# Gated mixer, gated FFN and two latent-attention layers over 256 tokens

A Trainium2 kernel in raw Bass, and a series of changes to it. Each change is traced through the code, then its result is given.

`stream` walks a list of `Group` objects and records one weight product each on the TensorE, with activations and weights held as high and low float32r halves and sums kept in one of two PSUM pairs, `pm[0]` and `pm[1]`. Each group's `fin` is a generator that `pump` steps once after every k, so evacuations, transposes and attention work are recorded between the matmuls. A `Halves` object keeps, in `ready`, a token per feature tile; `stream` records the matmul for k only once `k in g.act.ready`, and the matmul waits on that token. `Queues.put` turns tokens into semaphore waits and gives each recorded call one increment, on the instruction that the call returns; these waits are what orders the engines. When the last group of layer 0 has been recorded, `renews` empties `xT3.ready`, `yT.ready`, `qlT.ready` and `kvT.ready`, so layer 1 must wait for its own tiles in the same buffers.

## The inputs

The reference program's inputs, by name, type and shape:

~~~text
x: float32 [1, 256, 2048]
norm_mix_pre: float32 [1, 2048]
w_in: float32 [1, 2048, 11280]
w_gate_up: float32 [1, 16, 1024]
b_gate: float32 [1, 1024]
w_pool: float32 [1, 4, 256, 256]
pool_scale: float32 [1, 1024]
gla_norm: float32 [1, 512]
w_branch_a: float32 [1, 1024, 2048]
w_branch_b: float32 [1, 2048, 2048]
b_branch_gates: float32 [1, 2, 2048]
w_out: float32 [1, 2048, 2048]
norm_mix_post: float32 [1, 2048]
norm_ffn_pre: float32 [1, 2048]
w_ffn_gate: float32 [1, 2048, 5632]
w_ffn_up: float32 [1, 2048, 5632]
w_ffn_down: float32 [1, 5632, 2048]
norm_ffn_post: float32 [1, 2048]
mem_2: float32 [1, 256, 2048]
positions_2: int32 [1, 256]
pre_norm_g_2: float32 [2, 2048]
w_in_2: float32 [2, 2048, 4928]
q_norm_g_2: float32 [2, 512]
w_uq_2: float32 [2, 512, 1536]
kv_norm_g_2: float32 [2, 256]
w_ukv_2: float32 [2, 256, 2048]
conv_w_2: float32 [2, 3, 512]
mem_norm_g_2: float32 [2, 2048]
w_mk_2: float32 [2, 2048, 512]
w_mv_2: float32 [2, 2048, 512]
w_o_2: float32 [2, 2048, 2048]
post_norm_g_2: float32 [2, 2048]
~~~

## The kernel

This version passes the check below. Parts that the changes do not touch are left out, as marked.

~~~python
from contextlib import ExitStack
import numpy as np
import concourse.bass as bass
from concourse import mybir
F32 = mybir.dt.float32
F32R = mybir.dt.float32r
I32 = mybir.dt.int32
ACT = mybir.ActivationFunctionType
ALU = mybir.AluOpType
AX = mybir.AxisListType
T = 256
DM = 2048
KD = DM // 128
DFF = 5632
EPS = 1e-6
NRAW, NSPLIT, AHEAD = 6, 4, 3
LEVELS = (32, 16, 8, 4, 2, 1)
TWO_PI = 6.283185307179586
C_ID, C_M, C_MASK, C_DEC, C_INV = 0, 128, 128 + 896, 128 + 2 * 896, 256 + 2 * 896
C_END = C_INV + 32
GAINS = {}
_at = 0
for _n, _w in (("mix_pre", 16), ("ffn_pre", 16), ("pre0", 16), ("pre1", 16), ("mem0", 16), ("mem1", 16),
               ("q0", 4), ("q1", 4), ("kv0", 2), ("kv1", 2), ("gla", 4), ("pool", 8), ("conv0", 12), ("conv1", 12)):
    GAINS[_n] = (_at, _w)
    _at += _w
G_END = _at
# ... lines 28 to 42 left out
    c[:, C_INV:C_INV + 32] = inv.astype(np.float32)
    pm = np.zeros((256, 4, 256), np.float64)
    for g, w in enumerate((2, 4, 8, 16)):
        for t in range(256):
            lo = max(t + 1 - w, 0)
            pm[lo:t + 1, g, t] = 1.0 / (t + 1 - lo)
            pm[t, g, t] -= 1.0
    pool = pm.astype(np.float32).reshape(2, 128, 1024).transpose(1, 0, 2).reshape(128, 2048)
    return c, np.ascontiguousarray(pool)
class Queues:
    def __init__(self, nc, ctx):
        self.nc, self.ctx = nc, ctx
        self.engines = {"sync": nc.sync, "gpsimd": nc.gpsimd, "scalar": nc.scalar, "vector": nc.vector,
                        "tensor": nc.tensor}
        self.sems, self.count = {}, {}
        self.waited = {e: {} for e in self.engines}
    def sem(self, name):
        if name not in self.sems:
            self.sems[name] = self.ctx.enter_context(self.nc.semaphore(name))
            self.count[name] = 0
        return self.sems[name]
    def put(self, engine, stage, fn, waits, by=1):
        sem = self.sem(stage)
        need = {}
        for w in waits:
            if w is not None:
                need[w[0]] = max(need.get(w[0], 0), w[1])
        for name, value in need.items():
            if self.waited[engine].get(name, 0) < value:
                self.waited[engine][name] = value
                self.engines[engine].wait_ge(self.sems[name], value)
        self.count[stage] += by
        fn(self.engines[engine]).then_inc(sem, by)
        return stage, self.count[stage]
    def pe(self, fn, *waits, stage="pe_bg"):
        return self.put("tensor", stage, fn, waits)
    def dve(self, fn, *waits, stage="dve_bg"):
        return self.put("vector", stage, fn, waits)
    def act(self, fn, *waits, stage="act_bg"):
        return self.put("scalar", stage, fn, waits)
    def pool(self, fn, *waits, stage="pool"):
        return self.put("gpsimd", stage, fn, waits)
    def dma(self, stage, out, in_, *waits):
        return self.put("sync", stage, lambda e: e.dma_start(out, in_), waits, by=16)
class Halves:
    def __init__(self, h, l):
        self.h, self.l, self.ready, self.read = h, l, {}, None
class Group:
    def __init__(self, act, cols, kts, per, fin, gain=None):
        self.act, self.cols, self.kts, self.per, self.fin, self.gain = act, cols, kts, per, fin, gain
        self.n = sum(w for _, w in cols)
        self.renews = ()
def chain(*gens):
    for g in gens:
        yield from g
def build(nc, a, cst, cpool, gains, out):
    with ExitStack() as ctx:
        q = Queues(nc, ctx)
        base = 1152
        def at(name, shape, off, dt=F32):
            return nc.alloc_sbuf_tensor_at(name, shape, dt, offset=base + int(off * 1024))
        ident = at("ident", [128, 128], 0)
        gain = at("gain", [128, G_END], 0.5)
        st = at("st", [128, 256], 1.5)
        junk = at("junk", [128, 512], 2.5)
        cM = at("cM", [128, 896], 4.5)
        cMask = at("cMask", [128, 7, 128], 8)
# ... lines 110 to 113 left out
        RA, RB, RC = 68, 100, 132
        def halves(name, nk, off_h, off_l):
            return Halves(at(name + "h", [128, nk, T], off_h, F32R), at(name + "l", [128, nk, T], off_l, F32R))
        pm = [ctx.enter_context(nc.psum_tensor(f"pm{i}", [128, 2, 512], F32)) for i in range(2)]
        pb = {i: ctx.enter_context(nc.psum_tensor(f"pb{i}", [128, 512], F32)) for i in (4, 5, 6, 7)}
        pm_free = [(), ()]
        bank_free = {4: (), 5: (), 6: (), 7: ()}
        busy = set()
# ... lines 122 to 132 left out
        def stat(n):
            cols[0] += n
            return st[:, cols[0] - n:cols[0]]
        gens = []
        def spawn(g):
            gens.append(g)
        def pump():
            for g in list(gens):
                try:
                    next(g)
                except StopIteration:
                    gens.remove(g)
# ... lines 145 to 153 left out
        t_c = [q.dma("d_c0", ident[:, :], cst[:, C_ID:C_ID + 128])]
        def split(ps_view, dst, kt0, n, gname, gi, toks):
            if gname is None:
                h = q.act(lambda e: e.activation(dst.h[:, kt0:kt0 + n, :], ps_view, ACT.Copy), *toks, stage="act_h")
# ... lines 158 to 167 left out
            return l
        def transposes(src, toks, nft, dst, kt0, gname=None, gi=0, free=(), after=None):
            pending = None
            def evacuate(p):
                b, i, n, t = p
                view = pb[b][:, 0:n * T].rearrange("p (n t) -> p n t", t=T)
                l = split(view, dst, kt0 + i, n, gname, gi + i, (t, *free))
                release(b, l)
                for j in range(n):
                    dst.ready[kt0 + i + j] = l
            for i in range(0, nft, 2):
                n = min(2, nft - i)
                while (b := acquire(6, 7)) is None:
                    if pending:
                        evacuate(pending)
                        pending = None
                    yield
                def run(e, i=i, n=n, b=b):
                    for j in range(n):
                        for half in range(2):
                            o = j * T + half * 128
                            ins = e.transpose(pb[b][:, o:o + 128], src(i + j, half), ident[:, :])
                    return ins
                t = q.pe(run, t_c[0], *bank_free[b], *toks(i), *(toks(i + 1) if n == 2 else ()), stage="pe_t")
                if pending:
                    evacuate(pending)
                pending = (b, i, n, t)
                if after is not None:
                    after(t)
                yield
            evacuate(pending)
        def copy_transposed(src, toks, nft, dst, put, free=(), after=None):
            for i in range(0, nft, 2):
                n = min(2, nft - i)
# ... lines 202 to 216 left out
                yield
        def rstd(parts, n, toks, into):
            width = parts[1]
            s = parts[0]
# ... lines 221 to 229 left out
        junk_t = [None]
        def squares(src, ssout, *toks):
            n = 1
            for d in src.shape[1:]:
# ... lines 234 to 271 left out
        def stream(groups):
# ... lines 273 to 275 left out
            for j in range(NRAW):
                load(j)
            n, pair = 0, 0
            for g in groups:
                until(lambda: pm_free[pair] is not None)
                acc, free = pm[pair], pm_free[pair]
                pm_free[pair] = None
                first, last = g.kts[0], g.kts[-1]
                for i in range(0, len(g.kts), g.per):
# ... lines 285 to 288 left out
                    for m, k in enumerate(kts):
                        until(lambda: k in g.act.ready)
                        def run(e, k=k, m=m, h=h, l=l):
                            s = slice(m * g.n, (m + 1) * g.n)
# ... lines 293 to 296 left out
                                e.matmul(o, g.act.h[:, k, t], l[:, s], start=False, stop=False)
                                ins = e.matmul(o, g.act.l[:, k, t], h[:, s], start=False, stop=(k == last))
                            return ins
                        tok = q.pe(run, split_done[n], g.act.ready[k], *free, stage="pe_w")
                        free = ()
                        pump()
                    pe_done.append(tok)
                    n += 1
                g.act.read = tok
                for act in g.renews:
                    act.ready.clear()
                def finish(g=g, acc=acc, tok=tok, pair=pair):
                    def free_now(*toks):
                        pm_free[pair] = toks
                    yield from g.fin(acc, tok, free_now)
                spawn(finish())
                pair = 1 - pair
            while gens:
                pump()
        x_in = a["x"].rearrange("b (h p) d -> p (b h) d", p=128)
        X0 = at("x0", [128, 2, DM], RC)
        t_x = [q.dma(f"d_x{h}", X0[:, h, :], x_in[:, h, :]) for h in range(2)]
        t_gain = q.dma("d_g", gain[:, :], gains)
        t_M = q.dma("d_cm", cM[:, :], cst[:, C_M:C_M + 896])
        t_M = q.dma("d_cm", cMask[:, :, :].rearrange("p a b -> p (a b)"), cst[:, C_MASK:C_MASK + 896])
        t_M = q.dma("d_cm", cDec[:, :], cst[:, C_DEC:C_DEC + 128])
        neg_half = stat(2)
        t_nh = q.pool(lambda e: e.memset(neg_half, -0.5))
        hT = halves("hT", 16, RA, RA + 16)
        rs1 = stat(2)
        ss1 = stat(8)
        def start():
            toks = []
            g = transposes(lambda ft, half: X0[:, half, ft * 128:(ft + 1) * 128], lambda ft: t_x, 16, hT, 0,
                           "mix_pre", after=lambda t: done.update(x0T=t))
            for i, _ in enumerate(g):
                if i < 8:
                    half, c = i // 4, i % 4
                    toks.append(squares(X0[:, half, c * 512:(c + 1) * 512], ss1[:, half * 4 + c:half * 4 + c + 1], *t_x))
                yield
            done["x0sq"] = toks[-1]
            done["rs1"] = rstd((ss1, DM), 4, toks, rs1)
        spawn(start())
        w_in = a["w_in"][0]
        o_p, o_q, o_k, o_v, o_g, o_r, o_gl = 0, 1024, 2048, 3072, 5120, 5136, 7184
# ... lines 342 to 344 left out
        wpool = at("wpool", [128, 8, T], RC + 24)
        t_pm = q.dma("d_pm", poolM[:, :, :, :].rearrange("p a g t -> p (a g t)"), cpool)
        t_wp = q.dma("d_wp", wpool[:, :, :], a["w_pool"][0].rearrange("g (c p) d -> p (g c) d", p=128))
        paT = halves("paT", 8, RC + 32, RC + 40)
        p_tok = {}
        def fin_p(c):
            def fin(acc, tok, free_now):
# ... lines 352 to 362 left out
                for i in range(2):
                    ft0 = 4 * c + 2 * i
                    while (b := acquire(4, 5)) is None:
                        yield
                    def run(e, ft0=ft0, b=b):
# ... lines 368 to 446 left out
        HV = [at(f"hv{h}", [128, 2, 512], RC + 8 * h) for h in range(4)]
        HQ = [at(f"hq{h}", [128, 2, T], RC + 8 * h + 4) for h in range(4)]
        HK = [at(f"hk{h}", [128, 2, T], RC + 8 * h + 6) for h in range(4)]
        oTp = [halves(f"oT{h}", 4, RC + 8 * h, RC + 8 * h + 4) for h in range(4)]
        class Heads:
            read = None
            ready = {}
            class part:
                def __init__(self, which):
                    self.which = which
                def __getitem__(self, i):
# ... lines 458 to 460 left out
        oT = Heads()
        oT.ready = {}
        STG = [at(f"stg{i}", [128, 2, 512], 180 + 4 * i) for i in range(2)]
        G2 = [at(f"g2{i}", [128, 2, 512], 200.5 + 4 * i) for i in range(2)]
# ... lines 465 to 467 left out
        AT = at("AT", [128, 2, 128], 192)
        TMP = at("TMP", [128, 7, 128], 193)
        ktm = [at(f"ktm{i}", [128, 2, T], 208.5 + 2 * i) for i in range(2)]
        kexp = at("kexp", [128, 2, T], 212.5)
        E = at("E", [128, 2, 7, T], RB + 16)
        eg = at("eg", [128, 2, 4], 220)
        ktm_free = [None, None]
        hin = {}
        def take4():
            for i in range(4):
                if ring4_free[i] is not None:
                    f = ring4_free[i]
                    ring4_free[i] = None
                    return i, f
            return None
        def fin_qk(h):
            def fin(acc, tok, free_now):
                while done["head"] < h - 2 or (s := take4()) is None:
                    yield
                i, f = s
                S = ring4[i]
                for half in range(2):
                    t = q.act(lambda e, half=half: e.activation(S[:, half, :], acc[:, half, :], ACT.Copy,
                                                                scale=rs1[:, half:half + 1]), tok, done["rs1"], *f)
                free_now(t)
                tk = q.dve(lambda e: e.tensor_copy(ktm[h % 2][:, :, :], S[:, :, 256:512]), t, ktm_free[h % 2])
                hin[h, "ktm"] = tk
                w = (done["x0T"], done["x0sq"], done["pool_pe"])
                last = []
                def put(ft, c, tr):
                    hin[h, "q" if ft < 2 else "k"] = c
                    last.append(tr)
                yield from copy_transposed(lambda ft, half: S[:, half, ft * 128:(ft + 1) * 128], (t,), 4,
                                           lambda i, n: (HQ if i == 0 else HK)[h][:, :, :], put, free=w)
                ring4_free[s[0]] = (tk, last[-1])
            return fin
        def fin_v(h):
            def fin(acc, tok, free_now):
                for half in range(2):
                    t = q.act(lambda e, half=half: e.activation(HV[h][:, half, :], acc[:, half, :], ACT.Copy,
                                                                scale=rs1[:, half:half + 1]), tok, done["rs1"],
                              done["x0T"], done["x0sq"], done["pool_pe"])
                free_now(t)
                hin[h, "v"] = t
                yield
                spawn(head(h))
            return fin
        rsil = {}
        def fin_r(h):
            def fin(acc, tok, free_now):
                while (s := take4()) is None:
                    yield
                i, f = s
                for half in range(2):
                    t = q.act(lambda e, half=half: e.activation(ring4[i][:, half, :], acc[:, half, :], ACT.Silu,
                                                                scale=rs1[:, half:half + 1]), tok, *f)
                free_now(t)
                rsil[h] = (i, t)
                yield
            return fin
        done["head"] = -1
        done["e_free"] = ()
        done["S_free"] = None
        def head(h):
            while done["head"] != h - 1 or "la" not in done or (4 in busy) or (5 in busy):
                yield
            busy.update((4, 5))
            Q, K, V = HQ[h], HK[h], HV[h]
# ... lines 536 to 612 left out
            R = ring4[ri]
# ... lines 614 to 673 left out
        BI = [at(f"bi{i}", [128, 512], 196.5 + 2 * i) for i in range(2)]
# ... lines 675 to 678 left out
        def fin_gate(c, br):
            i = bi_n[0] % 2
            bi_n[0] += 1
            def fin(acc, tok, free_now):
                bt = q.dma(f"d_bi{i}", BI[i][:, :], b_br[br:br + 1, c * 512:(c + 1) * 512].broadcast_to([128, 512]),
                           bi_free[i])
                while (s := take4()) is None:
                    yield
                r, f = s
                G = ring4[r]
                for half in range(2):
                    t = q.dve(lambda e, half=half: e.scalar_tensor_tensor(
                        G[:, half, :], acc[:, half, :], rs1[:, half:half + 1], BI[i][:, :], ALU.mult, ALU.add), tok, bt, *f)
                bi_free[i] = t
                free_now(t)
                yield
                t = q.act(lambda e: e.activation(G[:, :, :], G[:, :, :], ACT.Sigmoid), t)
                gate_in[c, br] = (r, t)
                yield
            return fin
        def fin_branch(c, br):
            def fin(acc, tok, free_now):
                while (c, br) not in gate_in:
                    yield
                r, tg = gate_in[c, br]
                G = ring4[r]
                t = q.dve(lambda e: e.tensor_tensor(G[:, :, :], acc[:, :, :], G[:, :, :], ALU.mult), tok, tg)
                free_now(t)
                if br == 0:
                    done["ga", c] = t
                    return
                yield
                r0, _ = gate_in[c, 0]
                G0 = ring4[r0]
                t = q.dve(lambda e: e.tensor_tensor(G0[:, :, :], G0[:, :, :], G[:, :, :], ALU.add), t, done["ga", c])
                ring4_free[r] = (t,)
                lastt = []
                yield
                yield from transposes(lambda ft, half: G0[:, half, ft * 128:(ft + 1) * 128], lambda ft: (t,), 4, mixT,
                                      4 * c, free=(done["gla_end"],), after=lastt.append)
                ring4_free[r0] = (lastt[-1],)
                done["mix", c] = lastt[-1]
            return fin
        X = at("X", [128, 2, DM], RC)
        WO = at("WO", [128, 2, DM], RC + 16)
        BC = at("BC", [128, DM], RC + 32)
        MEM = at("MEM", [128, 2, DM], RC + 40)
# ... lines 726 to 730 left out
            def fin(acc, tok, free_now):
                w = []
                for half in range(2):
                    w.append(squares(acc[:, half, :], ssq[:, half * 4 + c:half * 4 + c + 1], tok))
                cs = slice(c * 512, (c + 1) * 512)
                for half in range(2):
                    t = q.dve(lambda e, half=half: e.tensor_tensor(WOt[:, half, cs], acc[:, half, :], BCt[:, cs], ALU.mult),
                              *w, bct(), *[p() for p in prior])
                free_now(t)
                done[tag, c] = (t, w[-1])
                yield
            return fin
        def residual(tag, WOt, Xt, ssq, xt, dstT, gname, sq_next, rs_next, free, out_dma=False):
# ... lines 744 to 746 left out
            tr = rstd((ssq, DM), 4, [done[tag, 3][1]], r)
            txs = {}
            sq = []
            def add(c):
                cs = slice(c * 512, (c + 1) * 512)
                for half in range(2):
                    txs[c, half] = q.dve(lambda e, half=half: e.scalar_tensor_tensor(
                        Xt[:, half, cs], WOt[:, half, cs], r[:, half:half + 1], Xt[:, half, cs], ALU.mult, ALU.add),
                        tr, done[tag, c][0], xt())
            if out_dma:
                o = out.rearrange("b (h p) d -> p (b h) d", p=128)
                for c in range(4):
                    add(c)
                    for half in range(2):
                        done["out"] = q.dma("d_out", o[:, half, c * 512:(c + 1) * 512],
                                            Xt[:, half, c * 512:(c + 1) * 512], txs[c, half])
                return
            lastt = []
            add(0)
            for c in range(4):
                if c < 3:
                    add(c + 1)
                yield from transposes(lambda ft, half: Xt[:, half, (4 * c + ft) * 128:(4 * c + ft + 1) * 128],
                                      lambda ft: (txs[c, 0], txs[c, 1]), 4, dstT, 4 * c, gname, 4 * c, free=free(),
                                      after=lastt.append)
                for half in range(2):
                    sq.append(squares(Xt[:, half, c * 512:(c + 1) * 512],
                                      sq_next[:, half * 4 + c:half * 4 + c + 1], txs[c, half]))
            done["rs", tag] = rstd((sq_next, DM), 4, sq, rs_next)
            done["xT", tag] = (lastt[-1], sq[-1])
        ssw, ss2, rs2 = stat(8), stat(8), stat(2)
        def bcast(name, dst, src, *w):
            done[name] = q.dma("d_bc", dst[:, :], src.broadcast_to([128, DM]), *w)
        def mem_prep():
            while ("mix", 3) not in done:
                yield
            yield
            w = (done["yb"], done["mix", 3])
            for h in range(2):
# ... lines 786 to 802 left out
        MST = [at(f"mst{i}", [128, 2, 512], 188 + 4 * i) for i in range(2)]
        def fin_mk(l):
            def fin(acc, tok, free_now):
                while "rsm" not in done:
                    yield
                S = MST[l]
                for half in range(2):
                    t = q.act(lambda e, half=half: e.activation(S[:, half, :], acc[:, half, :], ACT.Copy,
                                                                scale=rsm[:, half:half + 1]), tok, done["rsm"])
                free_now(t)
                def put(ft, c, tr):
                    done["mkT", l] = c
                yield from copy_transposed(lambda ft, half: S[:, half, ft * 128:(ft + 1) * 128], (t,), 4,
                                           lambda i, n: mkT[l][:, i:i + n, :], put)
            return fin
        def fin_mv(l):
            def fin(acc, tok, free_now):
                while "rsm" not in done:
                    yield
                for half in range(2):
                    t = q.act(lambda e, half=half: e.activation(mv[l][:, half, :], acc[:, half, :], ACT.Copy,
                                                                scale=rsm[:, half:half + 1]), tok, done["rsm"])
                free_now(t)
                done["mv", l] = t
                yield
            return fin
        facc = at("facc", [128, 2, DM], RC + 16)
        FST = [at(f"fst{i}", [128, 2, 512], RC + 32 + 4 * i) for i in range(2)]
# ... lines 831 to 844 left out
            def fin(acc, tok, free_now):
                while (s := take2(fst_free)) is None or ("rs", "wo1") not in done:
                    yield
                i, f = s
                for half in range(2):
                    t = q.act(lambda e, half=half: e.activation(FST[i][:, half, :], acc[:, half, :], ACT.Silu,
                                                                scale=rs2[:, half:half + 1]), tok, done["rs", "wo1"], *f)
                free_now(t)
                fhold[c] = (i, t)
                yield
            return fin
        def fin_fup(c, part, kt0):
            def fin(acc, tok, free_now):
                while c not in fhold:
                    yield
                i, tg = fhold[c]
                S = FST[i]
                for half in range(2):
                    t = q.dve(lambda e, half=half: e.scalar_tensor_tensor(
                        S[:, half, :], acc[:, half, :], rs2[:, half:half + 1], S[:, half, :], ALU.mult, ALU.mult), tok, tg)
                free_now(t)
                yield
                lastt = []
                dst = fT[part % 2]
                if kt0 == 0:
                    dst.ready.clear()
                    dst.free = dst.read
                yield from transposes(lambda ft, half: S[:, half, ft * 128:(ft + 1) * 128], lambda ft: (t,), 4, dst, kt0,
                                      free=(dst.free, memT.read, done["xT", "wo1"][1]), after=lastt.append)
                fst_free[i] = (lastt[-1],)
            return fin
        def fin_down(part, c):
            def fin(acc, tok, free_now):
                cs = slice(c * 512, (c + 1) * 512)
                if part == 0:
                    t = q.act(lambda e: e.activation(facc[:, :, cs], acc[:, :, :], ACT.Copy), tok,
                              *done["xT", "wo1"])
                else:
                    t = q.dve(lambda e: e.tensor_tensor(facc[:, :, cs], acc[:, :, :], facc[:, :, cs], ALU.add),
                              tok, done["facc", c])
                free_now(t)
                done["facc", c] = t
                if part == 2 and c == 0:
                    bcast("bc2", BC2, a["norm_ffn_post"], memT.read, done["xT", "wo1"][1])
                if part == 3:
                    w = []
                    yield
                    for half in range(2):
                        w.append(squares(facc[:, half, cs], ssf[:, half * 4 + c:half * 4 + c + 1], t))
                    for half in range(2):
                        t = q.dve(lambda e, half=half: e.tensor_tensor(facc[:, half, cs], facc[:, half, cs], BC2[:, cs],
                                                                       ALU.mult), *w, done["bc2"])
                    done["ffn", c] = (t, w[-1])
                yield
# ... lines 899 to 922 left out
        def rope_tables():
# ... lines 924 to 927 left out
            for h in range(2):
                tp = q.dma("d_pos", posi[:, h:h + 1], a["positions_2"][0:1, h * 128:(h + 1) * 128].rearrange("a p -> p a"), *w)
            tp = q.dma("d_pos", invf[:, :], cst[:, C_INV:C_INV + 32], *w)
            yield
            pf = stat(2)
# ... lines 933 to 938 left out
            big2 = 12582912.0 * 2048.0
            def step(fn):
                nonlocal t
                t = q.dve(fn, t)
            step(lambda e: e.tensor_scalar(n, an, 1.0 / TWO_PI, big, ALU.mult, ALU.add))
            step(lambda e: e.tensor_scalar(n, n, -big, None, ALU.add))
# ... lines 945 to 948 left out
            rest = TWO_PI
            first = True
            for bits in (8, 18, 29, 48):
                c = float(np.floor(rest * 2.0 ** bits + 0.5) / 2.0 ** bits) if bits < 48 else float(np.float32(rest))
# ... lines 953 to 961 left out
            ts = t
            step(lambda e: e.tensor_scalar(r, r, TWO_PI / 4, None, ALU.add))
            step(lambda e: e.tensor_scalar(mk, r, pi, None, ALU.is_gt))
            step(lambda e: e.scalar_tensor_tensor(r, mk, -TWO_PI, r, ALU.mult, ALU.add))
            yield
            step(lambda e: e.tensor_scalar(r, r, pi, -pi, ALU.min, ALU.max))
            tc = q.act(lambda e: e.activation(cosT[:, :, :], r, ACT.Sin), t)
            done["rope"] = (ts, tc)
        done["rope_free"] = None
        done["ropeo_free"] = ()
        def rope(src, dst, heads, toks, free):
            x1, x2 = src
            d1, d2 = dst
            sh = [128, 2, heads, 32]
            cb = cosT[:, :, :].unsqueeze(2).broadcast_to(sh)
            sb_ = sinT[:, :, :].unsqueeze(2).broadcast_to(sh)
            v = [r[:, :, 0:heads, :] for r in rtmp]
            w = (*toks, *done["rope"], done["rope_free"])
            q.dve(lambda e: e.tensor_tensor(v[0], x1, cb, ALU.mult), *w)
            t1 = q.dve(lambda e: e.tensor_tensor(v[1], x2, sb_, ALU.mult))
# ... lines 982 to 989 left out
        def layer(l):
# ... lines 991 to 997 left out
            oq, okv, ogb, ogc, oxi, oqm, ogt = 0, 512, 832, 1344, 1856, 2368, 2880
            ssq, rsq, sskv, rskv = stat(2), stat(2), stat(2), stat(2)
            def rs_tok():
                return done["rs", src_tag]
            def need_rs():
                return ("rs", src_tag) in done
            def take_s2():
                return take2(s2_free)
            def prior():
                return (done["prior", l],)
            def fin_ql(acc, tok, free_now):
                while not need_rs() or (s := take_s2()) is None:
                    yield
                i, f = s
                S = S2[i]
# ... lines 1013 to 1016 left out
                w = [squares(S[:, half, :], ssq[:, half:half + 1], t) for half in range(2)]
                ent["rsq"] = rstd((ssq, 512), 1, w, rsq)
                yield
                lt = []
# ... lines 1021 to 1023 left out
            def fin_kv(acc, tok, free_now):
# ... lines 1025 to 1027 left out
                S = S2[i]
# ... lines 1029 to 1044 left out
                def put(ft, c, x):
                    ent["kpe"] = c
                    done["kpd_free"] = x
# ... lines 1048 to 1050 left out
            def fin_qm(acc, tok, free_now):
# ... lines 1052 to 1054 left out
                S = S2[i]
# ... lines 1056 to 1060 left out
                def put(ft, c, x):
                    ent["qm", ft] = c
                    lt.append(x)
# ... lines 1064 to 1068 left out
                def fin(acc, tok, free_now):
                    while not need_rs():
                        yield
                    for half in range(2):
                        t = q.act(lambda e, half=half: e.activation(gates[g][:, half, :], acc[:, half, :], ACT.Silu,
                                                                    scale=rs[:, half:half + 1]), tok, rs_tok(), *prior(),
                                  done.get(("gate_free", g)))
                    free_now(t)
                    ent["gate", g] = t
                    yield
                return fin
            def attend(lane, scores, keys, v, scale, gate_ap, gate_key, kt, extra):
# ... lines 1081 to 1084 left out
                P, PT = Pt[lane], PTt[lane]
# ... lines 1086 to 1136 left out
                lt = []
                yield from transposes(lambda ft, half: ys[:, half, :], lambda ft: (t8,), 1, yT, kt,
                                      free=(qlT.read, kvT.read), after=lt.append)
                par_p[lane] = lt[-1]
                return t7, t8
            def mem_heads():
                while ("mkT", l) not in done or ("mv", l) not in done:
                    yield
                def one(lane):
                    for h in (lane, lane + 2):
                        hs = slice(h * 128, h * 128 + 128)
                        e7, e8 = yield from attend(
                            lane, [(lambda qh, h=h: qmT[:, h, qh * 128:qh * 128 + 128], mkT[l][:, h, :])],
                            (ent["qm", h], done["mkT", l], done["mv", l]),
                            lambda kk, hs=hs: mv[l][:, kk, hs], 128.0 ** -0.5, gates[3][:, :, hs], ("gate", 3), 12 + h,
                            (done["gla_end"],))
                        ent["mem_end", lane] = e7
                        done["gate_free", 3] = e8
                    ent["mem", lane] = True
                spawn(one(0))
                spawn(one(1))
                return
                yield
            def fin_uq(j):
                def fin(acc, tok, free_now):
                    while "rsq" not in ent or done["ropeo_free"] is None or (s := take_s2()) is None:
                        yield
                    ropeo, done["ropeo_free"] = done["ropeo_free"], None
                    i, f = s
                    S = S2[i][:, :, 0:384]
                    for half in range(2):
                        t = q.act(lambda e, half=half: e.activation(S[:, half, :], acc[:, half, 0:384], ACT.Copy,
                                                                    scale=rsq[:, half:half + 1]), tok, ent["rsq"], *f)
                    free_now(t)
                    sv = S.rearrange("p a (h d) -> p a h d", h=2)
                    rv = rope_o[:, :, :].rearrange("p a (h d) -> p a h d", h=2)
                    tr = rope((sv[:, :, :, 128:160], sv[:, :, :, 160:192]), (rv[:, :, :, 0:32], rv[:, :, :, 32:64]), 2,
                              (t,), ropeo)
                    yield
                    lt = []
                    def put(ft, c, x):
                        ent["qT", 2 * j + ft] = c
                        lt.append(x)
                    yield from copy_transposed(lambda ft, half: S[:, half, ft * 192:ft * 192 + 128], (t,), 2,
                                               lambda i, n: qT[:, 2 * j:2 * j + 2, :], put, free=prior())
                    def put2(ft, c, x):
                        ent["qTr", j] = c
                        done["ropeo_free"] = (x,)
                    yield from copy_transposed(lambda ft, half: rope_o[:, half, :], (tr,), 1,
                                               lambda i, n: qTr[:, j:j + 1, :], put2, free=prior())
                    s2_free[i] = (lt[-1], tr)
                return fin
            def fin_ukv(j):
                def fin(acc, tok, free_now):
                    while "rskv" not in ent or (s := take_s2()) is None:
                        yield
                    while ("mem", 0) not in ent or ("mem", 1) not in ent:
                        yield
                    i, f = s
                    S = S2[i]
# ... lines 1197 to 1207 left out
                    def put(ft, c, x):
                        ent["kT", 2 * j + ft] = c
                        lt.append(x)
                    yield
                    yield from copy_transposed(lambda ft, half: S[:, half, ft * 128:ft * 128 + 128], (t,), 2,
                                               lambda i, n: kT[:, 2 * j:2 * j + 2, :], put,
                                               free=(ent["mem_end", 0], ent["mem_end", 1], *prior()))
                    s2_free[i] = (lt[-1],)
                    ent["heads"] = 2 * j + 2
                    if j == 0:
                        spawn(heads(0))
                        spawn(heads(1))
                return fin
            def heads(lane):
                for h in range(lane, 8, 2):
                    while ent["heads"] <= h or "kpe" not in ent:
                        yield
                    hs = slice((h % 4) * 128, (h % 4) * 128 + 128)
                    r = slice(64 * (h % 2), 64 * (h % 2) + 64)
                    e7, e8 = yield from attend(
                        lane, [(lambda qh, h=h: qT[:, h, qh * 128:qh * 128 + 128], kT[:, h, :]),
                               (lambda qh, h=h, r=r: qTr[r, h // 2, qh * 128:qh * 128 + 128], kpeT[r, :])],
# ... lines 1230 to 1247 left out
            def fin_xi(acc, tok, free_now):
# ... lines 1249 to 1251 left out
                S = S2[i]
# ... lines 1253 to 1260 left out
                def put(ft, c, x):
                    lt.append(x)
                    cp.append(c)
# ... lines 1264 to 1314 left out
                def fin(acc, tok, free_now):
                    if c == 0:
                        bcast(("bco", l), BC3, a["post_norm_g_2"][l:l + 1, :], ent["att", 0], ent["att", 1])
                    yield from inner(acc, tok, free_now)
                return fin
            def G(act, w, c0, n, fin, kts, per=2):
                return Group(act, [(w[:, c0:c0 + n], n)], kts, per, fin)
# ... lines 1322 to 1327 left out
            gs += [G(xT3, w_i, ogt + 512, 512, fin_gt(1), k16), G(xT3, w_i, ogt + 1024, 512, fin_gt(2), k16),
                   G(xT3, w_i, ogc, 512, fin_gc, k16), G(xT3, w_i, oxi, 512, fin_xi, k16),
                   G(xT3, w_i, ogb, 512, fin_gb, k16)]
            ko = [12, 13, 14, 15, 0, 1, 2, 3, 4, 5, 6, 7, 8, 9, 10, 11]
            gs += [G(yT, w_o, 512 * c, 512, fin_o(c), ko) for c in range(4)]
            return gs, sso
        qmT = at("qmT", [128, 4, T], RC + 28)
# ... lines 1335 to 1337 left out
        rs4, ss4 = stat(2), stat(8)
        k16 = list(range(16))
        def G(act, w, c0, n, fin, kts=k16, per=2, gain=None):
            return Group(act, [(w[:, c0:c0 + n], n)], kts, per, fin, gain)
# ... lines 1342 to 1349 left out
        for c in range(4):
            groups.append(G(hT, w_in, o_gl + 512 * c, 512, fin_gate(c, 0)))
            groups.append(G(hT, w_in, o_gl + 2048 + 512 * c, 512, fin_gate(c, 1)))
            groups.append(G(paT, w_a, 512 * c, 512, fin_branch(c, 0), list(range(8))))
            groups.append(G(oT, w_b, 512 * c, 512, fin_branch(c, 1)))
        mark = groups[-1]
        f0 = mark.fin
        def mark_fin(acc, tok, free_now):
            done["yb"] = tok
            spawn(mem_prep())
            spawn(rope_tables())
            yield from f0(acc, tok, free_now)
        mark.fin = mark_fin
        w_out = a["w_out"][0]
# ... lines 1364 to 1368 left out
        def out_fin(acc, tok, free_now):
            spawn(residual("wo1", WO, X, ssw, lambda: done["X"], x2T, "ffn_pre", ss2, rs2, lambda: (mixT.read,)))
            yield from f1(acc, tok, free_now)
        last_out.fin = out_fin
        for l in range(2):
            groups.append(G(memT, a["w_mk_2"][l], 0, 512, fin_mk(l), gain=f"mem{l}"))
            groups.append(G(memT, a["w_mv_2"][l], 0, 512, fin_mv(l), gain=f"mem{l}"))
        wg, wu, wd = a["w_ffn_gate"][0], a["w_ffn_up"][0], a["w_ffn_down"][0]
        parts = [(0, 3), (3, 3), (6, 3), (9, 2)]
        def gate_up(part):
            c0, n = parts[part]
            return [g for i in range(n) for g in (
                G(x2T, wg, 512 * (c0 + i), 512, fin_fgate(c0 + i)),
                G(x2T, wu, 512 * (c0 + i), 512, fin_fup(c0 + i, part, 4 * i)))]
        def down(part):
            c0, n = parts[part]
            rows = wd[c0 * 512:(c0 + n) * 512, :]
            return [G(fT[part % 2], rows, 512 * c, 512, fin_down(part, c), list(range(4 * n))) for c in range(4)]
        groups += gate_up(0) + gate_up(1) + down(0) + gate_up(2) + down(1) + gate_up(3) + down(2) + down(3)
        last_ffn = groups[-1]
        f2 = last_ffn.fin
        def ffn_fin(acc, tok, free_now):
            spawn(residual("ffn", facc, X, ssf, lambda: None, xT3, "pre0", ss3, rs3, lambda: (x2T.read,)))
            yield from f2(acc, tok, free_now)
            done["prior", 0] = tok
        last_ffn.fin = ffn_fin
        g0, sso0 = layer(0)
        groups += g0
        last_l0 = groups[-1]
        f3 = last_l0.fin
        def l0_fin(acc, tok, free_now):
            spawn(residual("lay0", WO2, X, sso0, lambda: None, xT3, "pre1", ss4, rs4, lambda: (xT3.read,)))
            yield from f3(acc, tok, free_now)
            done["prior", 0] = done["prior", 1] = tok
        last_l0.fin = l0_fin
        last_l0.renews = (xT3, yT, qlT, kvT)
        g1, sso1 = layer(1)
        groups += g1
        last_l1 = groups[-1]
        f4 = last_l1.fin
        def l1_fin(acc, tok, free_now):
            spawn(residual("lay1", WO2, X, sso1, lambda: None, None, None, None, None, None, out_dma=True))
            yield from f4(acc, tok, free_now)
        last_l1.fin = l1_fin
        stream(groups)
        block = ctx.enter_context(nc.Block())
        @block.sync
        def _(sync):
            sync.wait_ge(q.sems["d_out"], done["out"][1])
_INS = ["x", "w_in", "w_gate_up", "b_gate", "w_pool", "w_branch_a", "w_branch_b", "b_branch_gates", "w_out",
        "norm_mix_post", "w_ffn_gate", "w_ffn_up", "w_ffn_down", "norm_ffn_post", "mem_2", "positions_2", "w_in_2",
        "w_uq_2", "w_ukv_2", "w_mk_2", "w_mv_2", "w_o_2", "post_norm_g_2"]
def layout(inputs):
    cols = {
        "mix_pre": inputs["norm_mix_pre"][0], "ffn_pre": inputs["norm_ffn_pre"][0],
        "pre0": inputs["pre_norm_g_2"][0], "pre1": inputs["pre_norm_g_2"][1],
        "mem0": inputs["mem_norm_g_2"][0], "mem1": inputs["mem_norm_g_2"][1],
        "q0": inputs["q_norm_g_2"][0], "q1": inputs["q_norm_g_2"][1],
# ... lines 1427 to 1431 left out
def kernel(**inputs):
    import concourse.bacc as _bacc
    from concourse.bass_utils import run_bass_kernel_spmd as _run
    nc = _bacc.Bacc("TRN2", target_bir_lowering=False, num_devices=1, dynamic_dma_scratch_size=1024)
    c, pool = shape_constants()
    arrays = {n: np.ascontiguousarray(inputs[n]) for n in _INS}
    arrays["gains"] = layout(inputs)
    arrays["cst"] = c
    arrays["cpool"] = pool
    a, feed = {}, {}
    for n, v in arrays.items():
        feed[f"in_{n}"] = v
        a[n] = nc.dram_tensor(f"in_{n}", v.shape, mybir.dt.from_np(v.dtype), kind="ExternalInput").ap()
    out = nc.dram_tensor("out_0", (1, T, DM), F32, kind="ExternalOutput").ap()
    build(nc, a, a["cst"], a["cpool"], a["gains"], out)
    r = _run(nc, [feed], core_ids=[0])
    return r.results[0]["out_0"]
~~~

## The check

Each version is built for the chip and then run in the instruction-level simulator with its race detector on. The run must end, and the outputs must be finite and agree with the reference within bounds. A version can fail by a data race (a PSUM bank conflict among them), a semaphore race, a deadlock, NaN or inf, wrong values, a read of memory that it has not written, or a refusal by the build. The simulator fills memory that was never written with NaN and refuses most reads of bytes that still belong to an earlier tile.

## Change 1, to the kernel above

~~~diff
--- before.py
+++ after.py
@@ -1,4 +1,5 @@
 from contextlib import ExitStack
+from types import CellType, FunctionType
 import numpy as np
 import concourse.bass as bass
 from concourse import mybir
@@ -49,13 +50,20 @@
             pm[t, g, t] -= 1.0
     pool = pm.astype(np.float32).reshape(2, 128, 1024).transpose(1, 0, 2).reshape(128, 2048)
     return c, np.ascontiguousarray(pool)
+def frozen(fn, seen):
+    if not isinstance(fn, FunctionType) or not fn.__closure__:
+        return fn
+    if fn not in seen:
+        seen[fn] = fn
+        cells = tuple(CellType(frozen(c.cell_contents, seen)) for c in fn.__closure__)
+        seen[fn] = FunctionType(fn.__code__, fn.__globals__, fn.__name__, fn.__defaults__, cells)
+    return seen[fn]
 class Queues:
     def __init__(self, nc, ctx):
         self.nc, self.ctx = nc, ctx
-        self.engines = {"sync": nc.sync, "gpsimd": nc.gpsimd, "scalar": nc.scalar, "vector": nc.vector,
-                        "tensor": nc.tensor}
+        self.lists = {e: [] for e in ("tensor", "vector", "scalar", "gpsimd", "sync")}
         self.sems, self.count = {}, {}
-        self.waited = {e: {} for e in self.engines}
+        self.waited = {e: {} for e in self.lists}
     def sem(self, name):
         if name not in self.sems:
             self.sems[name] = self.ctx.enter_context(self.nc.semaphore(name))
@@ -70,9 +78,10 @@
         for name, value in need.items():
             if self.waited[engine].get(name, 0) < value:
                 self.waited[engine][name] = value
-                self.engines[engine].wait_ge(self.sems[name], value)
+                self.lists[engine].append(lambda e, s=self.sems[name], v=value: e.wait_ge(s, v))
         self.count[stage] += by
-        fn(self.engines[engine]).then_inc(sem, by)
+        fn = frozen(fn, {})
+        self.lists[engine].append(lambda e: fn(e).then_inc(sem, by))
         return stage, self.count[stage]
     def pe(self, fn, *waits, stage="pe_bg"):
         return self.put("tensor", stage, fn, waits)
@@ -91,7 +100,6 @@
     def __init__(self, act, cols, kts, per, fin, gain=None):
         self.act, self.cols, self.kts, self.per, self.fin, self.gain = act, cols, kts, per, fin, gain
         self.n = sum(w for _, w in cols)
-        self.renews = ()
 def chain(*gens):
     for g in gens:
         yield from g
@@ -303,13 +311,15 @@
                     pe_done.append(tok)
                     n += 1
                 g.act.read = tok
-                for act in g.renews:
-                    act.ready.clear()
-                def finish(g=g, acc=acc, tok=tok, pair=pair):
+                def fin(g=g, acc=acc, tok=tok, pair=pair):
+                    rel = yield from g.fin(acc, tok)
+                    if rel is not None:
+                        pm_free[pair] = rel
+                def fin_early(g=g, acc=acc, tok=tok, pair=pair):
                     def free_now(*toks):
                         pm_free[pair] = toks
                     yield from g.fin(acc, tok, free_now)
-                spawn(finish())
+                spawn(fin_early())
                 pair = 1 - pair
             while gens:
                 pump()
@@ -328,7 +338,7 @@
         def start():
             toks = []
             g = transposes(lambda ft, half: X0[:, half, ft * 128:(ft + 1) * 128], lambda ft: t_x, 16, hT, 0,
-                           "mix_pre", after=lambda t: done.update(x0T=t))
+                           "mix_pre", after=lambda t: done.__setitem__("x0T", t))
             for i, _ in enumerate(g):
                 if i < 8:
                     half, c = i // 4, i % 4
@@ -1375,6 +1385,8 @@
             groups.append(G(memT, a["w_mv_2"][l], 0, 512, fin_mv(l), gain=f"mem{l}"))
         wg, wu, wd = a["w_ffn_gate"][0], a["w_ffn_up"][0], a["w_ffn_down"][0]
         parts = [(0, 3), (3, 3), (6, 3), (9, 2)]
+        class Down:
+            pass
         def gate_up(part):
             c0, n = parts[part]
             return [g for i in range(n) for g in (
@@ -1397,11 +1409,14 @@
         last_l0 = groups[-1]
         f3 = last_l0.fin
         def l0_fin(acc, tok, free_now):
+            xT3.ready.clear()
+            yT.ready.clear()
+            qlT.ready.clear()
+            kvT.ready.clear()
             spawn(residual("lay0", WO2, X, sso0, lambda: None, xT3, "pre1", ss4, rs4, lambda: (xT3.read,)))
             yield from f3(acc, tok, free_now)
             done["prior", 0] = done["prior", 1] = tok
         last_l0.fin = l0_fin
-        last_l0.renews = (xT3, yT, qlT, kvT)
         g1, sso1 = layer(1)
         groups += g1
         last_l1 = groups[-1]
@@ -1411,10 +1426,29 @@
             yield from f4(acc, tok, free_now)
         last_l1.fin = l1_fin
         stream(groups)
+        q.lists["sync"].append(lambda e, s=q.sems["d_out"], v=done["out"][1]: e.wait_ge(s, v))
         block = ctx.enter_context(nc.Block())
+        lists = q.lists
         @block.sync
-        def _(sync):
-            sync.wait_ge(q.sems["d_out"], done["out"][1])
+        def _(e):
+            for f in lists["sync"]:
+                f(e)
+        @block.gpsimd
+        def _(e):
+            for f in lists["gpsimd"]:
+                f(e)
+        @block.scalar
+        def _(e):
+            for f in lists["scalar"]:
+                f(e)
+        @block.vector
+        def _(e):
+            for f in lists["vector"]:
+                f(e)
+        @block.tensor
+        def _(e):
+            for f in lists["tensor"]:
+                f(e)
 _INS = ["x", "w_in", "w_gate_up", "b_gate", "w_pool", "w_branch_a", "w_branch_b", "b_branch_gates", "w_out",
         "norm_mix_post", "w_ffn_gate", "w_ffn_up", "w_ffn_down", "norm_ffn_post", "mem_2", "positions_2", "w_in_2",
         "w_uq_2", "w_ukv_2", "w_mk_2", "w_mv_2", "w_o_2", "post_norm_g_2"]
~~~

The change records each engine's waits and instructions in `q.lists` with closures copied by `frozen`, replays them inside one Block, and moves the `ready.clear()` calls from `stream` to `l0_fin`. Two things are to be checked: whether layer 0's entries in `xT3.ready` are gone before `stream` tests `k in g.act.ready` for layer 1, and whether every closure passed through `frozen` replays with its `put`-time values.

`l0_fin` contains `yield from`, so its body, with `xT3.ready.clear()` first, starts only when `pump` first steps it. `spawn(fin_early())` merely appends it to `gens`. `stream` then takes layer 1's first group, over `xT3`. Its test `pm_free[pair] is not None` already holds, because the fin of output group c = 2 calls `free_now(t)` before its first yield and was stepped during group c = 3. The test for k = 0 meets the sixteen entries written under "pre0" and passes. The matmul for k = 0 is recorded with layer 0's token, and only the `pump()` after it runs the four clears.

The refill of tile 0 comes from transposes recorded behind that matmul. TensorE matmuls complete in issue order (the Trainium skill, "TensorE: Matmul & The Clock Gate"), so the accesses are ordered and the old tile is read cleanly.

`frozen` copies each cell at `put`, and `k`, `m`, `h`, `l` are defaults of `run`; replay is faithful. That group sums 128 of its 2048 features from layer 0's input under the wrong gain, so the output is wrong.

Verdict: it gives wrong values.

Result: the version gave wrong values.

~~~text
output 0 (1, 256, 2048): relative error 4.317e-01 (under 2e-2 is asked for); farthest at (0, 202, 1334): -0.07427597045898438 for 14.522931098937988
~~~

## Change 2, to the kernel above

~~~diff
--- before.py
+++ after.py
@@ -1,4 +1,5 @@
 from contextlib import ExitStack
+from types import CellType, FunctionType
 import numpy as np
 import concourse.bass as bass
 from concourse import mybir
@@ -49,13 +50,20 @@
             pm[t, g, t] -= 1.0
     pool = pm.astype(np.float32).reshape(2, 128, 1024).transpose(1, 0, 2).reshape(128, 2048)
     return c, np.ascontiguousarray(pool)
+def frozen(fn, seen):
+    if not isinstance(fn, FunctionType) or not fn.__closure__:
+        return fn
+    if fn not in seen:
+        seen[fn] = fn
+        cells = tuple(CellType(frozen(c.cell_contents, seen)) for c in fn.__closure__)
+        seen[fn] = FunctionType(fn.__code__, fn.__globals__, fn.__name__, fn.__defaults__, cells)
+    return seen[fn]
 class Queues:
     def __init__(self, nc, ctx):
         self.nc, self.ctx = nc, ctx
-        self.engines = {"sync": nc.sync, "gpsimd": nc.gpsimd, "scalar": nc.scalar, "vector": nc.vector,
-                        "tensor": nc.tensor}
+        self.lists = {e: [] for e in ("tensor", "vector", "scalar", "gpsimd", "sync")}
         self.sems, self.count = {}, {}
-        self.waited = {e: {} for e in self.engines}
+        self.waited = {e: {} for e in self.lists}
     def sem(self, name):
         if name not in self.sems:
             self.sems[name] = self.ctx.enter_context(self.nc.semaphore(name))
@@ -70,9 +78,10 @@
         for name, value in need.items():
             if self.waited[engine].get(name, 0) < value:
                 self.waited[engine][name] = value
-                self.engines[engine].wait_ge(self.sems[name], value)
+                self.lists[engine].append(lambda e, s=self.sems[name], v=value: e.wait_ge(s, v))
         self.count[stage] += by
-        fn(self.engines[engine]).then_inc(sem, by)
+        fn = frozen(fn, {})
+        self.lists[engine].append(lambda e: fn(e).then_inc(sem, by))
         return stage, self.count[stage]
     def pe(self, fn, *waits, stage="pe_bg"):
         return self.put("tensor", stage, fn, waits)
@@ -84,6 +93,8 @@
         return self.put("gpsimd", stage, fn, waits)
     def dma(self, stage, out, in_, *waits):
         return self.put("sync", stage, lambda e: e.dma_start(out, in_), waits, by=16)
+def DBG(q, name, t, toks):
+    pass
 class Halves:
     def __init__(self, h, l):
         self.h, self.l, self.ready, self.read = h, l, {}, None
@@ -91,7 +102,6 @@
     def __init__(self, act, cols, kts, per, fin, gain=None):
         self.act, self.cols, self.kts, self.per, self.fin, self.gain = act, cols, kts, per, fin, gain
         self.n = sum(w for _, w in cols)
-        self.renews = ()
 def chain(*gens):
     for g in gens:
         yield from g
@@ -303,13 +313,15 @@
                     pe_done.append(tok)
                     n += 1
                 g.act.read = tok
-                for act in g.renews:
-                    act.ready.clear()
-                def finish(g=g, acc=acc, tok=tok, pair=pair):
+                def fin(g=g, acc=acc, tok=tok, pair=pair):
+                    rel = yield from g.fin(acc, tok)
+                    if rel is not None:
+                        pm_free[pair] = rel
+                def fin_early(g=g, acc=acc, tok=tok, pair=pair):
                     def free_now(*toks):
                         pm_free[pair] = toks
                     yield from g.fin(acc, tok, free_now)
-                spawn(finish())
+                spawn(fin_early())
                 pair = 1 - pair
             while gens:
                 pump()
@@ -328,7 +340,7 @@
         def start():
             toks = []
             g = transposes(lambda ft, half: X0[:, half, ft * 128:(ft + 1) * 128], lambda ft: t_x, 16, hT, 0,
-                           "mix_pre", after=lambda t: done.update(x0T=t))
+                           "mix_pre", after=lambda t: done.__setitem__("x0T", t))
             for i, _ in enumerate(g):
                 if i < 8:
                     half, c = i // 4, i % 4
@@ -773,6 +785,7 @@
                     sq.append(squares(Xt[:, half, c * 512:(c + 1) * 512],
                                       sq_next[:, half * 4 + c:half * 4 + c + 1], txs[c, half]))
             done["rs", tag] = rstd((sq_next, DM), 4, sq, rs_next)
+            DBG(q, tag, Xt, list(txs.values()))
             done["xT", tag] = (lastt[-1], sq[-1])
         ssw, ss2, rs2 = stat(8), stat(8), stat(2)
         def bcast(name, dst, src, *w):
@@ -1375,6 +1388,8 @@
             groups.append(G(memT, a["w_mv_2"][l], 0, 512, fin_mv(l), gain=f"mem{l}"))
         wg, wu, wd = a["w_ffn_gate"][0], a["w_ffn_up"][0], a["w_ffn_down"][0]
         parts = [(0, 3), (3, 3), (6, 3), (9, 2)]
+        class Down:
+            pass
         def gate_up(part):
             c0, n = parts[part]
             return [g for i in range(n) for g in (
@@ -1411,10 +1426,29 @@
             yield from f4(acc, tok, free_now)
         last_l1.fin = l1_fin
         stream(groups)
+        q.lists["sync"].append(lambda e, s=q.sems["d_out"], v=done["out"][1]: e.wait_ge(s, v))
         block = ctx.enter_context(nc.Block())
+        lists = q.lists
         @block.sync
-        def _(sync):
-            sync.wait_ge(q.sems["d_out"], done["out"][1])
+        def _(e):
+            for f in lists["sync"]:
+                f(e)
+        @block.gpsimd
+        def _(e):
+            for f in lists["gpsimd"]:
+                f(e)
+        @block.scalar
+        def _(e):
+            for f in lists["scalar"]:
+                f(e)
+        @block.vector
+        def _(e):
+            for f in lists["vector"]:
+                f(e)
+        @block.tensor
+        def _(e):
+            for f in lists["tensor"]:
+                f(e)
 _INS = ["x", "w_in", "w_gate_up", "b_gate", "w_pool", "w_branch_a", "w_branch_b", "b_branch_gates", "w_out",
         "norm_mix_post", "w_ffn_gate", "w_ffn_up", "w_ffn_down", "norm_ffn_post", "mem_2", "positions_2", "w_in_2",
         "w_uq_2", "w_ukv_2", "w_mk_2", "w_mv_2", "w_o_2", "post_norm_g_2"]
~~~

The change records instructions in per-engine lists with closures copied by `frozen`, replays them inside one Block, adds an empty `DBG`, and removes the `renews` field and its loop from `Group` and `stream`. Two things are to be checked: whether every closure replays with the values it had at `put`, and whether layer 1's `k in g.act.ready` tests are met only by layer 1's writes of `xT3`, `yT`, `qlT` and `kvT`.

`frozen` rebuilds each closure, and the functions it closes over, on new cells at `put`. Rebinding `g`, `acc` or `last` later cannot reach a recorded instruction, so replay matches recording.

`last_l0.renews` is still assigned, but nothing reads it, and the remaining `dst.ready.clear()` is for `fT`. `xT3.ready` therefore keeps layer 0's keys 0 to 15, and layer 1's first group passes every k test. The pump after k = 0 steps `l0_fin`, which spawns `residual`; the one after k = 1 steps `residual`, which records the transposes of tiles 0 and 1; the one after k = 2 records those of tiles 2 and 3 and leaves them in `pending`. `stream` records the matmuls for k = 3, and the next pump evacuates tiles 2 and 3.

That evacuation waits on `t`, from transposes ahead of the k = 3 matmuls, and on `xT3.read`, still layer 0's because `g.act.read = tok` follows the k loop. Nothing orders the write of `xT3.h` tile 3 behind the matmul reading it: a data race. The early k values also use stale activations, but outputs are compared only after the run.

Verdict: it fails with a data race.

Result: the version failed with a data race.

~~~text
RaceCondition: Single-core race (core 0)
WRITE(xT3h_142) without proper synchronization with prior op READ(xT3h_142) which is PE instruction #9048, but this WRITE is only synchronized with PE instructions through #9046.
Prior Instruction I-18376 :  PE Matmult out=[dt.float32@pm1_set:[[1024, 128], [1, 512]]] in=[dt.float32r@wl2_68_set+512:[[1024, 128], [1, 512]], dt.float32r@xT3h_142_set+768:[[4096, 128], [1, 128]]] start_tensor_calc=False stop_tensor_calc=False tile_size=(128, 128) tile_position=(0, 0) 
Current Instruction I-4714 : ACT Activation out=[dt.float32r@xT3h_142_set+768:[[4096, 128], [1, 256]]] in=[dt.float32@pb7_set+256:[[512, 128], [1, 256]], 0, dt.float32@gain_50_set+51:[[144, 128], [1, 1]], 0] func=ActivationFunctionType.Copy  update:S[act_h]++1
~~~

## Change 3, to the kernel above

~~~diff
--- before.py
+++ after.py
@@ -1,4 +1,5 @@
 from contextlib import ExitStack
+from types import CellType, FunctionType
 import numpy as np
 import concourse.bass as bass
 from concourse import mybir
@@ -49,13 +50,20 @@
             pm[t, g, t] -= 1.0
     pool = pm.astype(np.float32).reshape(2, 128, 1024).transpose(1, 0, 2).reshape(128, 2048)
     return c, np.ascontiguousarray(pool)
+def frozen(fn, seen):
+    if not isinstance(fn, FunctionType) or not fn.__closure__:
+        return fn
+    if fn not in seen:
+        seen[fn] = fn
+        cells = tuple(CellType(frozen(c.cell_contents, seen)) for c in fn.__closure__)
+        seen[fn] = FunctionType(fn.__code__, fn.__globals__, fn.__name__, fn.__defaults__, cells)
+    return seen[fn]
 class Queues:
     def __init__(self, nc, ctx):
         self.nc, self.ctx = nc, ctx
-        self.engines = {"sync": nc.sync, "gpsimd": nc.gpsimd, "scalar": nc.scalar, "vector": nc.vector,
-                        "tensor": nc.tensor}
+        self.lists = {e: [] for e in ("tensor", "vector", "scalar", "gpsimd", "sync")}
         self.sems, self.count = {}, {}
-        self.waited = {e: {} for e in self.engines}
+        self.waited = {e: {} for e in self.lists}
     def sem(self, name):
         if name not in self.sems:
             self.sems[name] = self.ctx.enter_context(self.nc.semaphore(name))
@@ -70,9 +78,10 @@
         for name, value in need.items():
             if self.waited[engine].get(name, 0) < value:
                 self.waited[engine][name] = value
-                self.engines[engine].wait_ge(self.sems[name], value)
+                self.lists[engine].append(lambda e, s=self.sems[name], v=value: e.wait_ge(s, v))
         self.count[stage] += by
-        fn(self.engines[engine]).then_inc(sem, by)
+        fn = frozen(fn, {})
+        self.lists[engine].append(lambda e: fn(e).then_inc(sem, by))
         return stage, self.count[stage]
     def pe(self, fn, *waits, stage="pe_bg"):
         return self.put("tensor", stage, fn, waits)
@@ -84,6 +93,8 @@
         return self.put("gpsimd", stage, fn, waits)
     def dma(self, stage, out, in_, *waits):
         return self.put("sync", stage, lambda e: e.dma_start(out, in_), waits, by=16)
+def DBG(q, name, t, toks):
+    pass
 class Halves:
     def __init__(self, h, l):
         self.h, self.l, self.ready, self.read = h, l, {}, None
@@ -328,7 +339,7 @@
         def start():
             toks = []
             g = transposes(lambda ft, half: X0[:, half, ft * 128:(ft + 1) * 128], lambda ft: t_x, 16, hT, 0,
-                           "mix_pre", after=lambda t: done.update(x0T=t))
+                           "mix_pre", after=lambda t: done.__setitem__("x0T", t))
             for i, _ in enumerate(g):
                 if i < 8:
                     half, c = i // 4, i % 4
@@ -1411,10 +1422,29 @@
             yield from f4(acc, tok, free_now)
         last_l1.fin = l1_fin
         stream(groups)
+        q.lists["sync"].append(lambda e, s=q.sems["d_out"], v=done["out"][1]: e.wait_ge(s, v))
         block = ctx.enter_context(nc.Block())
+        lists = q.lists
         @block.sync
-        def _(sync):
-            sync.wait_ge(q.sems["d_out"], done["out"][1])
+        def _(e):
+            for f in lists["sync"]:
+                f(e)
+        @block.gpsimd
+        def _(e):
+            for f in lists["gpsimd"]:
+                f(e)
+        @block.scalar
+        def _(e):
+            for f in lists["scalar"]:
+                f(e)
+        @block.vector
+        def _(e):
+            for f in lists["vector"]:
+                f(e)
+        @block.tensor
+        def _(e):
+            for f in lists["tensor"]:
+                f(e)
 _INS = ["x", "w_in", "w_gate_up", "b_gate", "w_pool", "w_branch_a", "w_branch_b", "b_branch_gates", "w_out",
         "norm_mix_post", "w_ffn_gate", "w_ffn_up", "w_ffn_down", "norm_ffn_post", "mem_2", "positions_2", "w_in_2",
         "w_uq_2", "w_ukv_2", "w_mk_2", "w_mv_2", "w_o_2", "post_norm_g_2"]
~~~

The change has `put` append waits and instructions to per-engine lists, with closures copied by `frozen`, and replays the lists inside one Block after `stream` returns; it also adds an empty `DBG`. Two things are to be checked: whether everything a deferred closure reads at replay, mutable objects included, equals its value at `put`, and whether each replayed list keeps every wait ahead of its instruction and the `d_out` wait last.

The `run` in `stream` holds `k`, `m`, `h` and `l` as defaults; `g`, `acc` and `last` are cells that the loop rebinds for the next group. `frozen` copies those cells at `put` and descends into functions such as `src` in `transposes`. Objects are shared, so their fields matter: a `Halves` changes in `ready`, `read` and `free`, but replayed closures index only its `h` and `l`, fixed at construction; `pb` and `g.n` are never altered. The `renews` loop, the `k in g.act.ready` tests and all counts still run while recording.

In `put` a wait is appended to `self.lists[engine]` with `s` and `v` as defaults, then the instruction to the same list. Each of the five bodies, opened one after another, walks only its own list front to back, so each engine keeps its former order. The "d_out" wait is appended after `stream` has drained `gens`, so it follows the eight output DMAs and asks for 8 × 16 = 128. The Block enters `ctx` last and closes before the semaphores are released. `DBG` is never called.

Verdict: it passes the check.

Result: the version passed the check.
